# A change to a kernel

A Trainium2 kernel in raw Bass. Each change is traced through the code before it is run; then its result is given, and at the end why.

## The inputs

From the reference program:

~~~python
D_MODEL = 2048
BATCH = 1
SEQ = 256
DEPTH = 1
EPS = 1e-6
HEAD_DIM = 128
GLA_HEADS = 4
GLA_DK = 64
GLA_DV = 128
GLA_GATE_RANK = 16
GLA_TAU = 16.0
GLA_CHUNK = 64
DIL_HEADS = 12
DIL_PATTERNS = ((128, 1), (512, 4), (2048, 16))
ROPE_THETA = 500000.0
ROPE_DIM = HEAD_DIM // 4
MASK_VALUE = -1e30
PEER_HEADS = 8
PEER_NKEYS = 128
PEER_NEXPERTS = PEER_NKEYS * PEER_NKEYS
PEER_QDIM = 256
PEER_TOPK = 16
PEER_TOKEN_BLOCK = 128
GLA_QK_W = GLA_HEADS * GLA_DK
GLA_V_W = GLA_HEADS * GLA_DV
DIL_W = DIL_HEADS * HEAD_DIM
MIX_W = GLA_V_W + DIL_W
IN_SPLITS = (GLA_QK_W, GLA_QK_W, GLA_V_W, GLA_GATE_RANK, GLA_GATE_RANK, GLA_V_W, DIL_W, DIL_W, DIL_W)
IN_W = sum(IN_SPLITS)
MEM_LEN = 256
MIX_W_2 = D_MODEL
LRU_W = MIX_W_2 // 4
LRU_BLOCKS = 4
LRU_CONV = 4
LRU_C = 8.0
ML_W = 3 * MIX_W_2 // 8
ML_HEADS = 4
ML_DH = ML_W // ML_HEADS
ML_QKV_BLOCK = 4
ML_CONV = 4
ML_CHUNK = 128
MO_W = MIX_W_2 - LRU_W - ML_W
MO_HEADS = 6
MO_DH = MO_W // MO_HEADS
MOBA_BLOCK = 256
XA_DH = 128
def setup_inputs(seed=0):
    out = dict(first_inputs(seed))
    for name, value in second_inputs(seed + 1).items():
        if name != "x":
            out[name + "_2"] = value
    return out
def setup_inputs(seed=0):
    import zlib
    import numpy as np
    out = dict(_drawn_inputs(seed))
    spreads = {}
    factors = {'gla_bias_f': 2.737,
     'gla_out_g': 3.418,
     'q_norm_g': 5.546,
     'k_norm_g': 5.154,
     'mix_norm_g_2': 2.759,
     'lru_conv_b_2': 2.798,
     'lru_ba_2': 23.104,
     'lru_bx_2': 8.0,
     'ml_conv_b_2': 5.744,
     'ml_bi_2': 64.0,
     'ml_norm_g_2': 8.0,
     'xa_norm_g_2': 8.0,
     'mem_norm_g_2': 8.0,
     'final_norm_g_2': 7.48}
    for name, (base, spread) in spreads.items():
        noise = np.random.default_rng([zlib.crc32(name.encode()), seed]).standard_normal(out[name].shape)
        drawn = base * np.exp(spread * noise) if base else spread * noise
        out[name] = jnp.asarray(drawn.astype(out[name].dtype))
    for name, factor in factors.items():
        out[name] = (out[name] * factor).astype(out[name].dtype)
    return out
~~~

## The kernel

This version passes the check below. Parts that the changes do not touch are left out, as marked.

~~~python
import math
from contextlib import ExitStack
import numpy as np
import concourse.bass as bass
from concourse import mybir
F32 = mybir.dt.float32
F32R = mybir.dt.float32r
U32 = mybir.dt.uint32
I32 = mybir.dt.int32
ALU = mybir.AluOpType
ACT = mybir.ActivationFunctionType
AX = mybir.AxisListType
P = 128
D = 2048
T = 256
NT = T // P
KC = D // P
EPS = 1e-6
LN_EPS = 1e-5
NEG = -1e30
GLA_H, GLA_DK, GLA_DV, GLA_RANK, GLA_CHUNK, GLA_TAU = 4, 64, 128, 16, 64, 16.0
DIL_H, HD = 12, 128
ROPE = 32
HALF = ROPE // 2
PATTERNS = ((128, 1), (512, 4), (2048, 16))
PEER_H, PEER_K, PEER_TOP = 8, 128, 16
LRU_W, ML_W, MO_W = 512, 768, 768
# ... lines 28 to 50 left out
    count = sum(((np.abs(q // d - k // d) <= w // (2 * d)) & (q % d == k % d)).astype(int) for w, d in PATTERNS)
# ... lines 52 to 65 left out
    return np.ascontiguousarray(b.reshape(MO_H, NT, P, T).transpose(2, 0, 1, 3), dtype=np.float32).reshape(P, -1)
def pack(parts):
    at, n = {}, 0
    for name, a in parts.items():
        at[name] = (n, a.shape[1])
        n += a.shape[1]
    return np.ascontiguousarray(np.concatenate(list(parts.values()), axis=1)), at
def shaped(ap, *dims):
    if len(dims) == 1:
        return ap
    names = "abcd"[:len(dims)]
    return ap.rearrange(f"p ({' '.join(names)}) -> p {' '.join(names)}", **dict(zip(names, dims)))
GATE_M = 72
FIRST_CONSTS = P + 5 * KC
class Area:
    def __init__(self, *aps):
        self.aps = list(aps)
        self.used = [0] * len(aps)
    def take(self, *dims, parts=P):
        n = int(np.prod(dims))
        for i, ap in enumerate(self.aps):
            if self.used[i] + n <= ap.shape[1]:
                at = self.used[i]
                self.used[i] += n
                return shaped(ap[0:parts, at:at + n], *dims)
        raise ValueError(f"no room for {dims}")
class Chain:
    def __init__(self, eng, sem, count=0):
        self.eng, self.sem, self.count = eng, sem, count
# ... lines 95 to 98 left out
class Program:
    def __init__(self, nc, ctx, ins, out, where):
        self.nc, self.ctx, self.ins, self.out, self.where = nc, ctx, ins, out, where
        self.chunks = self.used = self.groups = 0
# ... lines 103 to 110 left out
        self.act_r = self.rounded("act_r", KC * T)
        self.mix_t = self.sb("mix_t", KC * T)
        self.mix_r = self.rounded("mix_r", KC * T)
# ... lines 114 to 118 left out
        self.sums = self.sb("sums", NT * 4 + 2)
        self.work = self.sb("work", 6144)
        self.work_r = self.rounded("work_r", 6144)
        self.banks = [ctx.enter_context(nc.psum_tensor(f"bank{i}", [P, 512], F32)) for i in range(8)]
        self.x3 = shaped(self.x[:, :], NT, D)
        self.act3 = shaped(self.act_t[:, :], KC, T)
# ... lines 125 to 130 left out
        self.squared, self.square_count = self.lasting_sem("squared"), 0
# ... lines 132 to 138 left out
    def sb(self, name, n):
        return self.ctx.enter_context(self.nc.sbuf_tensor(name, [P, n], F32))
    def rounded(self, name, n):
        return self.nc.alloc_sbuf_tensor_at(name, [P, n], F32R, offset=self.nc.sbuf_base - 4 * n)
    def lasting_sem(self, name):
        return self.ctx.enter_context(self.nc.semaphore(name))
    def sem(self, name):
        self.stage_sems.append(self.nc.alloc_semaphore(name=name))
        return self.stage_sems[-1]
# ... lines 148 to 152 left out
            def _(pool):
                for a in starts:
                    b = a
                    while b in nums:
                        b += 1
                    pool.sem_clear(range(a, b))
# ... lines 159 to 162 left out
        at = NT * 4
        act.activation(self.sums[:, at:at + 1], self.c("ones")[:, 0:1], ACT.Sqrt)
    def load_exp(self, act):
        at = NT * 4 + 1
        act.activation(self.sums[:, at:at + 1], self.c("ones")[:, 0:1], ACT.Exp)
    def c(self, name, *dims):
        at, n = self.where[name]
        return shaped(self.const[:, at:at + n], *(dims or (n,)))
DEEP = 2
SLOTS = 16 // DEEP
PER_TICK = 4 // DEEP
AHEAD = 3
class Job:
    def __init__(self, w, kind, dest, act, m=P, keep=None, add=False, deep=None):
        self.w, self.kind, self.dest, self.act, self.m, self.add = w, kind, dest, act, m, add
        self.keep = keep or m
        self.blocks, _, _, self.cols = w.shape
        self.groups = self.cols // m if kind == "feat" else NT
        self.deep = deep or DEEP
        self.chunks = KC // self.deep
        self.add_waits = ()
        self.taken_beside = self.squared_beside = False
        self.scale = None
        if kind == "fold":
            self.blocks, self.chunks = 4, 4 // self.deep
# ... lines 188 to 191 left out
class Chunk:
    def __init__(self, job, b, s):
        self.job, self.b, self.s = job, b, s
        self.opening, self.completing = s == 0, s == job.chunks - 1
        self.needs = []
class Stream:
    def __init__(self, k, order, banks=range(8), late_banks=None):
        self.k, self.chunks, self.taken, self.started = k, [], {}, 0
        open_blocks, turn = {}, 0
# ... lines 201 to 226 left out
    def at(self, job, b, s=0):
        return next(p for p, c in enumerate(self.chunks) if c.job is job and c.b == b and c.s == s)
    def load(self, sp, p):
        c = self.chunks[p]
        if c.load_wait is not None:
            sp.wait_ge(*c.load_wait)
        src = c.job.w[0] if c.job.kind == "fold" else c.job.w[c.b]
        deep = c.job.deep
        at = deep * (c.b * c.job.chunks + c.s if c.job.kind == "fold" else c.s)
# ... lines 236 to 243 stand in the diff
        self.load, self.scalar, self.vector, self.tensor, self.pool = [], [], [], [], []
    def runner(self, eng, programs):
# ... lines 246 to 255 left out
def project(k, stream, name, splits=(), upcoming=None, beside=None, junk=None):
    nc = k.nc
    beside = beside or Beside()
    chunks = stream.chunks
    act_high, act_low = k.sem(name + "_act_high"), k.sem(name + "_act_low")
    plain = lambda ap: ap.bitcast(F32)
    def high(c):
        return k.pieces_r[:, SLOTS + c.slot, 0:c.job.deep * c.job.cols]
    def low(c):
# ... lines 265 to 272 left out
    def split_high(act, n):
        src, hi, lo = splits[n]
        act.activation(hi, src, ACT.Copy).then_inc(act_high, 1)
    def split_low(dve, n):
        src, hi, lo = splits[n]
# ... lines 278 to 300 left out
    with nc.Block() as block:
        @block.sync
        def _(sp):
            at, rest = beside.runner(sp, beside.load)
            for p in range(len(chunks)):
                at_tick(at, p - AHEAD * PER_TICK)
                if p >= stream.started:
                    stream.load(sp, p)
            rest(len(chunks) // PER_TICK - AHEAD)
            if upcoming is not None:
                upcoming.start(sp)
        if beside.pool:
            @block.gpsimd
            def _(pool):
                at, rest = beside.runner(pool, beside.pool)
                rest(0)
# ... lines 317 to 357 left out
        def _(pe):
            at, rest = beside.runner(pe, beside.tensor)
            for p, c in enumerate(chunks):
# ... lines 361 to 367 left out
                for q in range(job.deep):
                    if q % 4 == 0 and q // 4 < len(parts_at(p)):
                        pe.wait_ge(act_low, parts_at(p)[q // 4] + 1)
                    for g, i in enumerate(c.banks):
                        if c.opening and q == 0 and c.bank_waits[g] is not None:
# ... lines 373 to 383 left out
                        if q == job.deep - 1 and c.completing:
                            m.then_inc(k.group_done, 1)
# ... lines 386 to 448 stand in the diff
        self.h3 = shaped(h[:, 0:NT * H_W], NT, H_W)
        self.gd_t = h[0:32, NT * H_W:NT * H_W + T]
        area = Area(h[:, NT * H_W + T:])
# ... lines 452 to 456 left out
        self.ms1, self.sd1, self.rstd1 = (area.take(NT) for _ in range(3))
        area = Area(x[:, :])
# ... lines 459 to 462 left out
        area = Area(w[:, :])
        self.keep = area.take(2, NT, GLA_H, P)
# ... lines 465 to 467 left out
        self.turned = shaped(w[:, 0:2048], 2 * DIL_G, T)
# ... lines 469 to 471 left out
        self.mix_r, self.act_r = shaped(k.mix_r[:, :], KC, T), shaped(k.act_r[:, :], KC, T)
        area = Area(w[:, 5120:5632])
        self.ms, self.sd = area.take(NT), area.take(NT)
# ... lines 475 to 480 left out
def norm1_beside(k, mem, beside, stream, name="norm1"):
    B, gain, ins = k.banks, k.c("norm1_g"), k.ins
    x_hi, x_lo = shaped(k.mix_r[:, :], KC, T), shaped(k.act_r[:, :], KC, T)
    junk = shaped(k.h[:, 0:NT * D], NT, 4, 512)
    ident_in, const_in, x_turned, x_high, x_low, squared_act, squared_dve, own, meaned, rooted, inverted = (
# ... lines 486 to 493 left out
    def load(sp):
        yield -AHEAD
        sp.dma_start(k.const[:, 0:FIRST_CONSTS], ins["consts"][:, 0:FIRST_CONSTS]).then_inc(ident_in, 16)
        for b in range(4):
            if b == 2:
                yield TICKS[b]
            sp.dma_start(k.x3[:, :, cols(b)], x_rows[:, :, cols(b)]).then_inc(x_in[b], 16)
        yield -AHEAD + 4
        sp.dma_start(k.const[:, FIRST_CONSTS:], ins["consts"][:, FIRST_CONSTS:]).then_inc(const_in, 16)
# ... lines 503 to 558 left out
        stream.chunks[n].needs = [(x_low, KC // 2 * (n + 1))]
    return const_in
def gla_beside(k, mem, beside, const_in, gates_in, qk_in, v_in, r_in, name="gla"):
    ins, B = k.ins, dict(zip(range(4, 8), k.banks[4:8]))
    h3, gd_t, up, bias, out_g = mem.h3, mem.gd_t, mem.up, mem.bias, mem.out_g
    la, tmp, grow, k_end, keep, q_t, k_t = mem.la, mem.tmp, mem.grow, mem.k_end, mem.keep, mem.q_t, mem.k_t
    state, decay, stats = mem.state, mem.decay, mem.stats
    q_in, k_in, y = grow, la, tmp
    S = lambda n: k.sem(f"{name}_{n}")
    arrived, cleared, summed = S("arrived"), S("cleared"), S("summed")
    logits, sized, exped, logged = (S(n) for n in ("logits", "sized", "exped", "logged"))
    la_ready, sums, tails, tails_out, exp_done, dec_done, q_done, k_done, ke_done = (S(n) for n in (
        "la_ready", "sums", "tails", "tails_out", "exp_done", "dec_done", "q_done", "k_done", "ke_done"))
    q_turned, q_out, k_turned, k_out, scores, kept, incs, states, o_done, o_sq, o_ms, o_sd, y_done, silu_done, y_turned, y_high, y_low = (
        S(n) for n in ("q_turned", "q_out", "k_turned", "k_out", "scores", "kept", "incs", "states", "o_done",
                       "o_sq", "o_ms", "o_sd", "y_done", "silu_done", "y_turned", "y_high", "y_low"))
# ... lines 575 to 581 left out
    def load(sp):
        yield 0
        sp.dma_start(up, ins["gla_up"]).then_inc(arrived, 16)
        sp.dma_start(bias, ins["gla_rows"][:, 0:512]).then_inc(arrived, 16)
        sp.dma_start(out_g, ins["gla_rows"][:, 512:1024]).then_inc(arrived, 16)
# ... lines 587 to 615 left out
        for bank, src, turned in ((4, q_in, q_turned), (6, k_in, k_turned)):
# ... lines 617 to 808 left out
DIL_G = 4
# ... lines 810 to 813 left out
def rotate_beside(k, mem, beside, blocks_in, name="rotate"):
    h3, gains, ss, sd, rs, rot = mem.h3, mem.gains, mem.qk_ss, mem.qk_sd, mem.qk_rs, mem.rot
    arrived, squared, meaned, rooted, rotated = (k.sem(f"{name}_{n}") for n in ("arrived", "squared", "meaned", "rooted", "rotated"))
    cos, sin = k.c("cos", NT, HALF), k.c("sin", NT, HALF)
    at = lambda n: (H_QD, H_KD)[n % 2] + n // 2 * 512
    def load(sp):
        yield 0
        sp.dma_start(gains, shaped(k.ins["qk_gain"], 2, HD)).then_inc(arrived, 16)
    def scalar(act):
        for n, tick in enumerate(QK_TICKS):
            yield tick
            act.wait_ge(*blocks_in[n])
            for i in range(QK_HEADS):
                t, j = divmod(i, DIL_G)
                act.activation(mem.qk_junk[:, i, :], h3[:, t, at(n) + j * HD:at(n) + (j + 1) * HD], ACT.Square,
                               accum_out=ss[:, n, i:i + 1]).then_inc(squared, 1)
            act.wait_ge(meaned, n + 1)
            act.activation(sd[:, n, :], rs[:, n, :], ACT.Sqrt).then_inc(rooted, 1)
# ... lines 832 to 860 left out
def dilated_beside(k, mem, beside, rotated, v_in, gla_low, in_ended, name="dilated"):
# ... lines 862 to 864 left out
    S = lambda n: k.sem(f"{name}_{n}")
    qk_turned, qk_taken, scored, biased, topped, exped, inverted, divided, turned, taken, mixed, stored, high, low = (S(n) for n in (
        "qk_turned", "qk_taken", "scored", "biased", "topped", "exped", "inverted", "divided", "turned", "taken", "mixed",
        "stored", "high", "low"))
    flat = lambda ap: ap.rearrange("p a b -> p (a b)")
    at = lambda n: (H_QD, H_KD)[n % 2] + n // 2 * 512
    GROUPS = DIL_H // DIL_G
    LAST = DIL_H - DIL_G
# ... lines 873 to 1001 left out
def norm2_beside(k, mem, beside, stream, out1, rstd, name="norm2"):
    B, gain = k.banks, k.c("norm2_g")
    turned, taken_act, taken_dve, own, meaned, rooted, inverted = (k.sem(f"{name}_{n}") for n in (
        "turned", "taken_act", "taken_dve", "own", "meaned", "rooted", "inverted"))
# ... lines 1006 to 1020 left out
    def scalar(act):
        for b, tick in enumerate(TICKS):
            yield tick
            if b == 3:
                act.wait_ge(meaned, 1)
                act.activation(mem.sd, mem.ms, ACT.Sqrt).then_inc(rooted, 1)
            act.wait_ge(turned, 2 * b + 1)
            for kc in (4 * b, 4 * b + 1):
                act.activation(k.act3[:, kc, :], turn_at(kc), ACT.Copy, scale=gain[:, kc:kc + 1]).then_inc(taken_act, 1)
# ... lines 1030 to 1045 left out
def first_block(k, from_act, residual, rstd):
    ins = k.ins
    mem = FirstMemory(k)
    gates = Job(ins["w_in_gates"], "feat", lambda b, g: mem.gd_t, from_act, m=GATE_M, keep=32, deep=KC // 2)
# ... lines 1050 to 1053 left out
        at = slice(n * s, n * s + n)
        return (mem.gla_hi[:, at, :], mem.gla_lo[:, at, :]) if at.start < GLA_H else (mem.out_hi(at), mem.out_lo(at))
    gla.scale = dil.scale = mem.rstd1
    out1 = Job(ins["w_out"], "tok", residual, mixed, add=True)
    order = [c for job in (gates, gla, dil) for c in job.in_order()] + out1.in_pairs()
    stream = Stream(k, order, banks=range(4), late_banks={(id(out1), 2): (4, 5), (id(out1), 3): (6, 7)})
    beside = Beside()
    const_in = norm1_beside(k, mem, beside, stream)
    gla_turned, gla_low = gla_beside(k, mem, beside, const_in, stream.out(gates, 0), *(stream.out(gla, b) for b in range(3)))
    squared, rotated = rotate_beside(k, mem, beside, [stream.out(dil, 3 * g + c) for g in range(DIL_H // DIL_G) for c in range(2)])
    last = stream.chunks[stream.at(dil, dil.blocks - 1, dil.chunks - 1)]
    low, stored = dilated_beside(k, mem, beside, rotated, [stream.out(dil, 3 * g + 2) for g in range(DIL_H // DIL_G)], gla_low,
                         (k.group_done, last.before + NT))
    x_back = k.sem("x_back")
    query_in = [k.sem(f"query_in{i}") for i in range(3)]
    keys_in, gain_in = k.sem("keys_in"), k.sem("gain_in")
    def load(sp):
# ... lines 1071 to 1085 left out
        stream.chunks[stream.at(out1, 0, s)].needs = [need]
# ... lines 1087 to 1098 left out
def query_piece(k, room, kc):
    half = KC // 2
    if room < 2:
        at = k.h[:, room * 4096 + kc // half * 2048:room * 4096 + kc // half * 2048 + 2048]
    else:
        at = k.h[:, 10240:12288] if kc >= half else k.mem_kv[:, :]
    return shaped(at, half, 2 * PEER_K)
def load_query(sp, k, head, loaded):
    w = k.ins["w_query"][head] if head < PEER_H else k.ins["xa_wkv"][head - PEER_H]
    room, _ = query_room(head)
# ... lines 1109 to 1115 stand in the diff
    query_there = lambda head: (query_in[query_room(head)[0]], 32 * query_room(head)[1])
    keys = shaped(k.h[:, 8192:10240], 2 * PEER_H, PEER_K)
    gain = k.h[:, 10240:12288]
    q_t = shaped(k.h[:, 12288:13312], 2, 2, T)
    xn = shaped(k.mix_t[:, :], NT, D)
# ... lines 1121 to 1125 left out
    mem = shaped(k.h[:, 8192:12288], NT, D)
    act_rows = shaped(k.act_t[:, :], NT, D)
    area = Area(k.work[:, :])
# ... lines 1129 to 1133 left out
    diag = area.take(2, P)
    coef = area.take(2, K)
    gates = area.take(2, K)
# ... lines 1137 to 1147 left out
    low, total, inv = area.take(2, 1), area.take(2, 1), area.take(2, 1)
    dots = area.take(2, K)
    gelu = area.take(2, K)
    S = lambda n: k.sem(f"{name}_{n}")
    query_done, query_out, scored, stored, staged_done = S("query_done"), S("query_out"), S("scored"), S("stored"), S("staged")
    first_query, first_out, first_scored, first_staged = (S(n) for n in ("first_query", "first_out", "first_scored", "first_staged"))
    selected, gated, gates_ready, own, act_own = (S(n) for n in ("selected", "gated", "gates_ready", "own", "act_own"))
    dotted, added, diag_ready, acc_out, gained = (S(n) for n in ("dotted", "added", "diag_ready", "acc_out", "gained"))
# ... lines 1156 to 1161 stand in the diff
            sp.wait_ge(gained, NT)
            load_query(sp, k, 2, query_in)
            for head in range(3, PEER_H):
                sp.wait_ge(query_done, query_before(head) + 1)
                load_query(sp, k, head, query_in)
            sp.wait_ge(scored, PEER_H)
            sp.dma_start(mem, ins["mem"].rearrange("(t p) d -> p t d", p=P)).then_inc(mem_in, 16)
# ... lines 1169 to 1174 stand in the diff
                bank = B[4 + p]
                if parts[0] == 0:
                    pe.wait_ge(*query_there(head))
                    if of_memory:
                        pe.wait_ge(query_out, head - 1)
                        pe.wait_ge(mem_out, TURNS)
# ... lines 1181 to 1230 left out
            pe.wait_ge(keys_in, 16)
            first_score(0)
            first_tokens(1, 0, B[5][:, 0:P], range(6, KC)).then_inc(first_query, 1)
# ... lines 1234 to 1244 left out
            for n in range(UNITS):
                for j in range(K):
                    if n < PEER_H - 2:
                        query(n + 2, n % 2, [j])
                    if n == PEER_H + 1 and j % 2 == 0:
# ... lines 1250 to 1255 stand in the diff
        @block.scalar
        def _(act):
            flat = lambda a: a.rearrange("p a b -> p (a b)")
            step = Chain(act, act_own)
            def take_query(head, p):
                act.wait_ge(query_done, head + 1)
                act.activation(flat(q_t[:, p, :, :]), B[4 + p][:, :], ACT.Copy).then_inc(query_out, 1)
            def stage(n, p):
                if n >= 2:
                    act.wait_ge(selected, n - 1)
                if n < PEER_H:
                    act.wait_ge(scored, n + 1)
                    act.activation(flat(staged[:, p, :, :]), B[6 + p][:, 0:256], ACT.Copy, scale=rstd[:, 0:1]).then_inc(staged_done, 1)
                    act.activation(later[:, n, :], B[6 + p][:, 256:512], ACT.Copy, scale=rstd[:, 1:2]).then_inc(stored, 1)
# ... lines 1270 to 1272 left out
                act.activation(flat(staged[:, p, :, :]), later[:, n - PEER_H, :], ACT.Copy).then_inc(staged_done, 1)
# ... lines 1274 to 1297 left out
            for c in range(2):
                act.wait_ge(first_scored, c + 1)
                act.activation(staged[:, 0, c, :], B[6 + c][:, 0:PEER_K], ACT.Copy, scale=rstd[:, 0:1]).then_inc(staged_done if c else first_staged, 1)
            act.wait_ge(query_done, 1)
            act.activation(q_t[:, 0, :, P:2 * P], shaped(B[0][:, 0:2 * P], 2, P), ACT.Copy).then_inc(query_out, 1)
            act.wait_ge(scored, 1)
            act.activation(later[:, 0, :], B[1][:, 0:2 * PEER_K], ACT.Copy, scale=rstd[:, 1:2]).then_inc(stored, 1)
            take_query(1, 1)
            gate(0, 0)
            for n in range(UNITS):
# ... lines 1308 to 1310 left out
                for j in range(K):
                    weigh(n, j)
                    if n == PEER_H - 1 and j == 4:
                        act.wait_ge(mem_in, 16)
                        for t in range(NT):
                            act.activation(act_rows[:, t, :], mem[:, t, :], ACT.Square, accum_out=mem_ms[:, t:t + 1]).then_inc(mem_squared, 1)
                    if n == PEER_H and j == 4:
                        act.wait_ge(mem_meaned, 1)
# ... lines 1319 to 1324 stand in the diff
                        for e in range(2):
                            kc = 2 * g + e
                            m = act.activation(k.act3[:, kc, :], B[4 + g % 4][:, e * T:(e + 1) * T], ACT.Copy,
                                               scale=k.c("mem_g")[:, kc:kc + 1])
                        m.then_inc(mem_out, 1)
# ... lines 1330 to 1335 left out
        def _(pool):
            for n in range(UNITS):
                pool.wait_ge(selected, n + 1)
                for j in range(K):
                    d = n * K + j
                    if d >= DEPTH:
                        pool.wait_ge(added, d - DEPTH + 1)
                    pool.nop(nofuse=True)
                    pool.indirect_dma_start(slots[:, d % DEPTH, :, :].rearrange("p a b -> p (a b)"), None, ins["peer_rows"],
                                            bass.IndirectOffsetOnAxis(ap=rows[:, n % 2, j:j + 1], axis=0)) \
                        .then_inc(row_in[d % DEPTH], 16)
        @block.vector
        def _(dve):
# ... lines 1349 to 1398 left out
            def take_sums(t):
                dve.wait_ge(added, (t + 1) * PEER_H * K)
                for c in range(4):
                    dst = k.x3[:, t, c * 512:(c + 1) * 512]
                    dve.tensor_tensor(dst, B[c][:, :], dst, ALU.add).then_inc(acc_out, 1)
# ... lines 1404 to 1406 left out
            for n in range(UNITS):
                p, t = n % 2, n // PEER_H
                pieces = select(n + 1, 1 - p) if n + 1 < UNITS else iter(())
                for j in range(K):
# ... lines 1411 to 1416 left out
                    if n == PEER_H - 1 and j == 12:
                        dve.wait_ge(mem_squared, NT)
                        dve.tensor_scalar(mem_rstd, mem_ms, 1.0 / D, EPS, ALU.mult, ALU.add).then_inc(mem_meaned, 1)
                    if n == PEER_H and j == 12:
                        dve.wait_ge(mem_rooted, 1)
                        dve.reciprocal(mem_ms, mem_sd).then_inc(mem_own, 1)
# ... lines 1423 to 1433 stand in the diff
def conv(dve, step, out, x, w, b, chunks, done):
    for c in chunks:
# ... lines 1436 to 1445 left out
class SecondMemory:
    def __init__(self, k):
# ... lines 1448 to 1451 left out
        area = Area(x[:, :])
        self.xc, self.gate_i, self.a, self.th = (area.take(CH, T) for _ in range(4))
        area = Area(w[:, :])
# ... lines 1455 to 1465 left out
        self.gates_t = area.take(T, parts=8)
# ... lines 1467 to 1482 left out
        self.oz = shaped(h[:, S_ML_OZ:S_ML_OZ + NT * 2 * ML_W], NT, 2 * ML_W)
# ... lines 1484 to 1508 left out
    def load(sp):
        yield 0
        sp.dma_start(par, ins["lru_cols"]).then_inc(arrived, 16)
        sp.dma_start(wa, ins["lru_wa"]).then_inc(arrived, 16)
        sp.dma_start(wx, ins["lru_wx"]).then_inc(arrived, 16)
# ... lines 1514 to 1553 left out
    def tensor(pe):
        yield 9
        pe.wait_ge(conv_done, 2)
        pe.wait_ge(arrived, 48)
        pe.wait_ge(sums_out, 1)
        for c in range(CH):
            for g, w in enumerate((wa, wx)):
                m = pe.matmul(B[c][:, g * T:(g + 1) * T], w[:, c, :], xc[:, c, :], start=True, stop=True)
            m.then_inc(gates_in, 1)
# ... lines 1563 to 1620 left out
    def load(sp):
        yield 0
        sp.dma_start(mem.ml_cols, ins["ml_cols"]).then_inc(arrived, 16)
        sp.dma_start(blk_w, ins["ml_qkv"]).then_inc(arrived, 16)
        sp.dma_start(bias, ins["ml_rows"][:, 0:8]).then_inc(arrived, 16)
        yield 18
        sp.wait_ge(lru_gates_out, 8)
        sp.dma_start(norm_g, ins["ml_rows"][:, 8:8 + ML_W]).then_inc(norm_in, 16)
# ... lines 1629 to 1988 left out
    def scalar(act):
        yield 47
        act.wait_ge(lru_done, 1)
        act.wait_ge(num_free, 3)
        act.activation(mem.lru_hi, mem.lru_z, ACT.Copy).then_inc(high, 1)
    def vector(dve):
        yield 47
        dve.wait_ge(high, 1)
        dve.tensor_tensor(mem.lru_lo, mem.lru_z, mem.lru_hi.bitcast(F32), ALU.subtract).then_inc(low, 1)
# ... lines 1998 to 2011 left out
    def load(sp):
        for h in range(MO_H):
            yield 44 + h
            sp.wait_ge(ml_done, NT)
            sp.dma_start(flat(alibi[:, h, :, :]), ins["alibi"][:, h * NT * T:(h + 1) * NT * T]).then_inc(arrived, 16)
# ... lines 2017 to 2115 left out
def residual_beside(k, beside, away, ml_done, back):
    def load(sp):
        for i in range(8):
            yield 50 + i
            sp.wait_ge(ml_done, NT)
            at = slice(i * 512, (i + 1) * 512)
            sp.dma_start(k.x[:, at], away[:, at]).then_inc(back, 16)
    beside.load.append(load)
def last_norm(k, gain, arrived, name="final"):
# ... lines 2125 to 2127 left out
    ms, sd, inv = area.take(NT), area.take(NT), area.take(NT)
    meaned, rooted, own, done, stored = (k.sem(f"{name}_{n}") for n in ("meaned", "rooted", "own", "done", "stored"))
    parts = [(t, slice(e * D // 2, (e + 1) * D // 2)) for t in range(NT) for e in range(2)]
    with nc.Block() as block:
        @block.sync
        def _(sp):
            for n, (t, cols) in enumerate(parts):
                sp.wait_ge(done, n + 1)
                sp.dma_start(k.out[t * P:(t + 1) * P, cols], y[:, t, cols]).then_inc(stored, 16)
            sp.wait_ge(stored, 16 * len(parts))
        @block.scalar
        def _(act):
            act.wait_ge(meaned, 1)
            act.activation(sd, inv, ACT.Sqrt).then_inc(rooted, 1)
        @block.vector
        def _(dve):
            dve.wait_ge(k.squared, k.square_count)
            dve.tensor_reduce(ms, k.sums3, AX.X, ALU.add).then_inc(own, 1)
            dve.wait_ge(own, 1)
            dve.tensor_scalar(inv, ms, 1.0 / D, EPS, ALU.mult, ALU.add).then_inc(meaned, 1)
            dve.wait_ge(rooted, 1)
            dve.reciprocal(inv, sd).then_inc(own, 1)
            dve.wait_ge(own, 2)
            dve.wait_ge(arrived, 16)
            for t, cols in parts:
                dve.scalar_tensor_tensor(y[:, t, cols], k.x3[:, t, cols], inv[:, t:t + 1], gain[:, cols], ALU.mult, ALU.mult).then_inc(done, 1)
def build(nc, ins, out, where):
    with ExitStack() as ctx:
        k = Program(nc, ctx, ins, out, where)
# ... lines 2157 to 2169 stand in the diff
        area = Area(k.h[:, S_SPARE + 64:S_ML_U])
        self.ms, self.sd, self.scale = (area.take(NT) for _ in range(3))
        self.top, self.den = area.take(XA_H, NT), area.take(2, XA_H, NT)
        self.q = shaped(k.h[:, 0:XA_H * T], XA_H, T)
        self.s_sb, self.p_sb, self.pt_sb = mem.mo_s, mem.mo_p, mem.mo_pt
        self.junk = shaped(k.h[:, S_MO_Q + MO_H * T:S_MO_Q + MO_H * T + NT * D], NT, 4, 512)
        self.hi = shaped(k.h_r[:, S_MO_V:S_MO_V + XA_H * T], XA_H, T)
        self.lo = shaped(k.h_r[:, S_MO_V - XA_H * T - 1024:S_MO_V - 1024], XA_H, T)
        self.gain = k.work[:, 512:512 + D]
def memory_beside(k, room, beside, stream, out2, mem_q, mem_out, name="xa"):
# ... lines 2180 to 2183 left out
    gain = k.c("xa_g")
    s_sb, p_sb, pt_sb, top, den = room.s_sb, room.p_sb, room.pt_sb, room.top, room.den
    S = lambda n: k.sem(f"{name}_{n}")
    x_turned, x_high, x_low, squared, summed, meaned, rooted, inverted, scale_done = (S(n) for n in (
        "x_turned", "x_high", "x_low", "squared", "summed", "meaned", "rooted", "inverted", "scale_done"))
    scored, biased, topped, exped, inv_done, divided, turned, taken, mixed, high, low, gain_in = (S(n) for n in (
# ... lines 2190 to 2196 left out
    def load(sp):
        yield at(4)
        last = stream.chunks[stream.at(out2, 3, out2.chunks - 1)]
        sp.wait_ge(k.group_done, last.before + NT)
        sp.dma_start(room.gain, k.ins["final_row"]).then_inc(gain_in, 16)
# ... lines 2202 to 2217 left out
        def turn(h):
            pe.wait_ge(divided, 2 * h + 2)
            if h >= 1:
                pe.wait_ge(taken, h)
            for t in range(NT):
                for s in range(NT):
                    m = pe.transpose(B[6][:, s * T + t * P:s * T + (t + 1) * P], p_sb[:, h % 2, t, s * P:(s + 1) * P], k.c("ident"))
            m.then_inc(turned, 1)
# ... lines 2226 to 2274 left out
        def take(h):
            act.wait_ge(turned, h + 1)
            if h >= 2:
                act.wait_ge(mixed, h - 1)
            act.activation(flat(pt_sb[:, h % 2, :, :]), B[6][:, :], ACT.Copy).then_inc(taken, 1)
# ... lines 2280 to 2380 left out
    beside.load.append(load)
    beside.tensor.append(tensor)
    beside.scalar.append(scalar)
    beside.vector.append(vector)
# ... lines 2385 to 2400 stand in the diff
            return mem.lru_hi[:, at, :], mem.lru_lo[:, at, :]
        at = slice(at.start - 4, at.stop - 4)
        return mem.rest_hi[:, at, :], mem.rest_lo[:, at, :]
    out2 = Job(ins["w_out_2"], "tok", residual, mixed, add=True)
    out2.squared_beside = True
    room = MemoryRoom(k, mem)
    mem_q = Job(ins["xa_wq"], "feat", lambda b, g: room.q[:, b, :], from_act, deep=KC // 2)
    mem_q.taken_beside = True
    mem_out = Job(ins["xa_wo"], "fold", residual, lambda s, n: (room.hi[:, n * s:n * s + n, :], room.lo[:, n * s:n * s + n, :]), add=True)
    order = [c for job in (gates, lru, ml_u, ml_oz, mo_v, mo) for c in job.in_order()] + out2.in_pairs()
    order += [(mem_q, h, s) for h, s in ((0, 0), (1, 0), (0, 1), (1, 1), (2, 0), (2, 1), (3, 0), (3, 1))]
# ... lines 2412 to 2422 stand in the diff
                                             stream.out(ml_oz, 2), lru_gates_out, a_done)
    lru_low = lru_split_beside(k, mem, beside, lru_done, num_free)
    mo_low = moba_beside(k, mem, beside, *([stream.out(mo, 3 * n + i) for n in range(2)] for i in range(3)), stream.out(mo_v, 1),
                         ml_done, ml_low)
    residual_beside(k, beside, away, ml_done, back)
    for e in range(2):
        for s, needs in enumerate(([(lru_low, 1)], [(ml_low, 2)], [(ml_low, 3), (mo_low, 1)], [(mo_low, 2)])):
# ... lines 2430 to 2436 stand in the diff
def blocks_of(w, cols):
    kk, n = w.shape
# ... lines 2439 to 2445 left out
def lay_out(i):
# ... lines 2447 to 2471 left out
    half = MO_W // 2
    mo = [cut(n) for n in (7, 8, 10)]
# ... lines 2474 to 2498 left out
def kernel(**inputs):
# ... lines 2500 to 2503 left out
    ins = {name: nc.dram_tensor(f"in_{name}_dram", a.shape, mybir.dt.from_np(a.dtype), kind="ExternalInput").ap()
# ... lines 2505 to 2509 left out
~~~

## The check

Each version is built for the chip and then run in the instruction-level simulator with its race detector on. The run must end, and the outputs must be finite and agree with the reference within bounds. A version can fail by a data race, a semaphore race, a deadlock, NaN or inf, wrong values, a read of memory that it has not written, or a refusal by the build. The simulator fills memory that was never written with NaN and refuses most reads of bytes that still belong to an earlier tile.

## Change 1, to the kernel above

~~~diff
--- before.py
+++ after.py
@@ -236,8 +236,8 @@
         dst = shaped(self.k.pieces[:, c.slot, 0:deep * c.job.cols], deep, c.job.cols)
         sp.dma_start(dst, src[:, at:at + deep, :]).then_inc(self.k.loaded[c.slot], 16)
         self.started = p + 1
-    def start(self, sp):
-        for p in range(min(SLOTS, len(self.chunks))):
+    def start(self, sp, count=SLOTS):
+        for p in range(min(count, len(self.chunks))):
             self.load(sp, p)
 class Beside:
     def __init__(self):
@@ -386,63 +386,71 @@
                         elif q == job.deep - 1 and g == job.groups - 1:
                             m.then_inc(k.slot_used, 1)
             rest(len(chunks) // PER_TICK)
-def normalise(k, name, src3, gain, dst3, upcoming=None, late=None):
-    nc = k.nc
-    xs = shaped(k.mix_t[:, :], NT, D)
-    area = Area(k.work[:, :])
-    ms, sd, rstd = area.take(NT), area.take(NT), area.take(NT)
-    squared, meaned, rooted = k.sem(name + "_squared"), k.sem(name + "_meaned"), k.sem(name + "_rooted")
-    inverted, scaled, turned = k.sem(name + "_inverted"), k.sem(name + "_scaled"), k.sem(name + "_turned")
-    own_squared, scaled_act = k.sem(name + "_own_squared"), k.sem(name + "_scaled_act")
-    out_act, out_dve = k.sem(name + "_out_act"), k.sem(name + "_out_dve")
-    half = lambda e: slice(e * D // 2, (e + 1) * D // 2)
-    with nc.Block() as block:
-        @block.sync
-        def _(sp):
-            if upcoming is not None:
-                upcoming.start(sp)
-            if late is not None:
-                late(sp)
-        @block.scalar
-        def _(act):
-            act.activation(xs[:, 0, :], src3[:, 0, :], ACT.Square, accum_out=ms[:, 0:1]).then_inc(squared, 1)
-            act.wait_ge(meaned, 1)
-            act.activation(sd[:, :], rstd[:, :], ACT.Sqrt).then_inc(rooted, 1)
-            act.wait_ge(inverted, 1)
-            for e in range(2):
-                act.activation(xs[:, 0, half(e)], src3[:, 0, half(e)], ACT.Copy, scale=ms[:, 0:1]).then_inc(scaled_act, 1)
-            for kc in range(0, KC, 2):
-                act.wait_ge(turned, kc + 1)
-                act.activation(dst3[:, kc, :], k.banks[kc % 8][:, 0:T], ACT.Copy, scale=gain[:, kc:kc + 1]) \
-                   .then_inc(out_act, 1)
-        @block.vector
-        def _(dve):
-            dve.tensor_tensor_reduce(xs[:, 1, :], src3[:, 1, :], src3[:, 1, :], 1.0, 0.0, ALU.mult, ALU.add, ms[:, 1:2]) \
-               .then_inc(own_squared, 1)
-            dve.wait_ge(squared, 1)
-            dve.wait_ge(own_squared, 1)
-            dve.tensor_scalar(rstd[:, :], ms[:, :], 1.0 / D, EPS, ALU.mult, ALU.add).then_inc(meaned, 1)
-            dve.wait_ge(rooted, 1)
-            dve.reciprocal(ms[:, :], sd[:, :]).then_inc(inverted, 1)
-            dve.wait_ge(inverted, 1)
-            for e in range(2):
-                dve.tensor_scalar(xs[:, 1, half(e)], src3[:, 1, half(e)], ms[:, 1:2], None, ALU.mult).then_inc(scaled, 1)
-            for kc in range(1, KC, 2):
-                dve.wait_ge(turned, kc + 1)
-                dve.tensor_scalar(dst3[:, kc, :], k.banks[kc % 8][:, 0:T], gain[:, kc:kc + 1], None, ALU.mult) \
-                   .then_inc(out_dve, 1)
-        @block.tensor
-        def _(pe):
-            for kc in range(KC):
-                if kc % (KC // 2) == 0:
-                    pe.wait_ge(scaled_act, kc // (KC // 2) + 1)
-                    pe.wait_ge(scaled, kc // (KC // 2) + 1)
-                if kc >= 8:
-                    pe.wait_ge(out_dve if kc % 2 else out_act, (kc - 8) // 2 + 1)
-                for t in range(NT):
-                    ins = pe.transpose(k.banks[kc % 8][:, t * P:(t + 1) * P], xs[:, t, kc * P:(kc + 1) * P],
-                                       k.c("ident"))
-                ins.then_inc(turned, 1)
+class MixNorm:
+    def __init__(self, k):
+        col = lambda i: k.sums[:, i:i + 1]
+        self.sum0, self.mean0, self.sd0, self.rstd0, self.half_a, self.half_b, self.sum1, self.mean1 = (col(i) for i in range(8))
+        self.sd1, self.rstd1 = self.half_a, self.half_b
+        self.diag = [k.h[:, 12288 + t * P:12288 + (t + 1) * P] for t in range(NT)]
+        self.hi, self.lo = shaped(k.act_r[:, :], KC, T), shaped(k.mix_r[:, :], KC, T)
+        self.junk = shaped(k.h[:, S_ML_OZ:S_ML_OZ + 2048], 2, 1024)
+        self.gain, self.banks = k.c("mix_g"), k.banks[4:8]
+    def turned_at(self, kc):
+        return self.banks[kc // 4][:, kc % 4 * P:(kc % 4 + 1) * P]
+    def turn(self, k, pe, t, g):
+        for kc in range(4 * g, 4 * g + 4):
+            m = pe.matmul(self.turned_at(kc), k.x3[:, t, kc * P:(kc + 1) * P], self.diag[t], start=True, stop=True)
+        return m
+    def take_high(self, act, t, kc):
+        return act.activation(self.hi[:, kc, t * P:(t + 1) * P], self.turned_at(kc), ACT.Copy, scale=self.gain[:, kc:kc + 1])
+    def take_low(self, dve, t, kc):
+        at = slice(t * P, (t + 1) * P)
+        return dve.scalar_tensor_tensor(self.lo[:, kc, at], self.turned_at(kc), self.gain[:, kc:kc + 1],
+                                        self.hi[:, kc, at].bitcast(F32), ALU.mult, ALU.subtract)
+def mix_norm_beside(k, norm, beside, stream, away, spilled, name="norm_mix"):
+    half_squared, meaned, rooted, inverted, diag_ready, turned, high, low, own = (k.sem(f"{name}_{n}") for n in (
+        "half_squared", "meaned", "rooted", "inverted", "diag_ready", "turned", "high", "low", "own"))
+    half = lambda e: k.x3[:, 1, e * 1024:(e + 1) * 1024]
+    def load(sp):
+        yield 0
+        sp.wait_ge(turned, 4)
+        sp.dma_start(away, k.x[:, :]).then_inc(spilled, 16)
+    def scalar(act):
+        yield -AHEAD
+        act.activation(norm.junk[:, 0, :], half(0), ACT.Square, accum_out=norm.half_a).then_inc(half_squared, 1)
+        act.wait_ge(meaned, 1)
+        act.activation(norm.sd1, norm.mean1, ACT.Sqrt).then_inc(rooted, 1)
+        yield -AHEAD + 1
+        for kc in range(KC):
+            act.wait_ge(turned, kc // 4 + 1)
+            norm.take_high(act, 1, kc).then_inc(high, 1)
+    def vector(dve):
+        yield -AHEAD
+        dve.tensor_tensor_reduce(norm.junk[:, 1, :], half(1), half(1), 1.0, 0.0, ALU.mult, ALU.add, norm.half_b).then_inc(own, 1)
+        dve.wait_ge(own, 1)
+        dve.wait_ge(half_squared, 1)
+        dve.tensor_tensor(norm.sum1, norm.half_a, norm.half_b, ALU.add).then_inc(own, 1)
+        dve.wait_ge(own, 2)
+        dve.tensor_scalar(norm.mean1, norm.sum1, 1.0 / D, EPS, ALU.mult, ALU.add).then_inc(meaned, 1)
+        dve.wait_ge(rooted, 1)
+        dve.reciprocal(norm.rstd1, norm.sd1).then_inc(inverted, 1)
+        dve.wait_ge(inverted, 1)
+        dve.tensor_scalar(norm.diag[1], k.c("ident"), norm.rstd1, None, ALU.mult).then_inc(diag_ready, 1)
+        yield -AHEAD + 1
+        for kc in range(KC):
+            dve.wait_ge(high, kc + 1)
+            norm.take_low(dve, 1, kc).then_inc(low, 1)
+    def tensor(pe):
+        yield 0
+        pe.wait_ge(diag_ready, 1)
+        for g in range(4):
+            norm.turn(k, pe, 1, g).then_inc(turned, 1)
+    beside.load.append(load)
+    beside.tensor.append(tensor)
+    beside.scalar.append(scalar)
+    beside.vector.append(vector)
+    for n in range(2):
+        stream.chunks[n].needs = [(low, KC // 2 * (n + 1))]
 class FirstMemory:
     def __init__(self, k):
         h, x, w = k.h, k.x, k.work
@@ -1109,7 +1117,7 @@
     half = KC // 2
     for kc in (0, half):
         sp.dma_start(query_piece(k, room, kc), w[:, kc:kc + half, :]).then_inc(loaded[room], 16)
-def peer(k, query_in, keys_in, gain_in, rstd, name="peer"):
+def peer(k, query_in, keys_in, gain_in, rstd, norm, upcoming, name="peer"):
     nc, ins, B = k.nc, k.ins, k.banks
     UNITS, K, DEPTH = NT * PEER_H, PEER_TOP, 4
     wq = lambda head, kc: query_piece(k, query_room(head)[0], kc)[:, kc % (KC // 2), :]
@@ -1156,6 +1164,9 @@
     mem_in, mem_squared, mem_meaned, mem_rooted, mem_own, mem_scaled, mem_turned, mem_out = (S(n) for n in (
         "mem_in", "mem_squared", "mem_meaned", "mem_rooted", "mem_own", "mem_scaled", "mem_turned", "mem_out"))
     row_in = [S(f"row_in{i}") for i in range(DEPTH)]
+    norm_squared, norm_meaned, norm_rooted, norm_inverted, norm_diag, norm_turned, norm_high, norm_low = (S(n) for n in (
+        "norm_squared", "norm_meaned", "norm_rooted", "norm_inverted", "norm_diag", "norm_turned", "norm_high", "norm_low"))
+    LAST, NORM_AT = UNITS - 1, (8, 10, 12, 14)
     with nc.Block() as block:
         @block.sync
         def _(sp):
@@ -1169,6 +1180,10 @@
             for head in range(KV0, KV1):
                 sp.wait_ge(query_done, query_before(head) + 1)
                 load_query(sp, k, head, query_in)
+            for i in range(DEPTH):
+                sp.wait_ge(row_in[i], 16 * (UNITS * K // DEPTH))
+            sp.wait_ge(added, UNITS * K - 2)
+            upcoming.start(sp, SLOTS // 2)
         @block.tensor
         def _(pe):
             def query(head, p, parts, of_memory=False):
@@ -1250,6 +1265,9 @@
                         turn_memory(j // 2)
                     if 0 <= n - PEER_H - 2 < KV1 - KV0:
                         query(n - 2, n % 2, [j], of_memory=True)
+                    if n == LAST and j in NORM_AT:
+                        pe.wait_ge(norm_diag, 1)
+                        norm.turn(k, pe, 0, NORM_AT.index(j)).then_inc(norm_turned, 1)
                     add_row(n, j)
                 if n < PEER_H - 2:
                     score(n + 2, n % 2)
@@ -1319,6 +1337,20 @@
                         act.activation(mem_sd, mem_rstd, ACT.Sqrt).then_inc(mem_rooted, 1)
                     if j == GATE_AT and n + 1 < UNITS:
                         gate(n + 1, 1 - p)
+                    if n == LAST and j == 1:
+                        act.wait_ge(acc_out, 4)
+                        act.activation(act_rows[:, 0, :], k.x3[:, 0, :], ACT.Square, accum_out=norm.sum0).then_inc(norm_squared, 1)
+                    if n == LAST and j == 3:
+                        act.wait_ge(norm_meaned, 1)
+                        act.activation(norm.sd0, norm.mean0, ACT.Sqrt).then_inc(norm_rooted, 1)
+                    if n == LAST and j == 6:
+                        act.wait_ge(norm_inverted, 1)
+                        act.activation(norm.diag[0], k.c("ident"), ACT.Copy, scale=norm.rstd0).then_inc(norm_diag, 1)
+                    if n == LAST and j - 1 in NORM_AT:
+                        g = NORM_AT.index(j - 1)
+                        act.wait_ge(norm_turned, g + 1)
+                        for kc in range(4 * g, 4 * g + 4):
+                            norm.take_high(act, 0, kc).then_inc(norm_high, 1)
                     if n == PEER_H + 1 and j % 2 == 1:
                         g = j // 2
                         act.wait_ge(mem_turned, g + 1)
@@ -1423,11 +1455,25 @@
                         dve.wait_ge(mem_own, 1)
                         for m in range(NT):
                             dve.tensor_scalar(mem[:, m, :], mem[:, m, :], mem_ms[:, m:m + 1], None, ALU.mult).then_inc(mem_scaled, 1)
+                    if n == LAST and j == 3:
+                        dve.wait_ge(norm_squared, 1)
+                        dve.tensor_scalar(norm.mean0, norm.sum0, 1.0 / D, EPS, ALU.mult, ALU.add).then_inc(norm_meaned, 1)
+                    if n == LAST and j == 6:
+                        dve.wait_ge(norm_rooted, 1)
+                        dve.reciprocal(norm.rstd0, norm.sd0).then_inc(norm_inverted, 1)
+                    if n == LAST and j in (12, 14):
+                        for kc in range(2 * j - 24, 2 * j - 20):
+                            dve.wait_ge(norm_high, kc + 1)
+                            norm.take_low(dve, 0, kc).then_inc(norm_low, 1)
                     d = n * K + j
                     row = slots[:, d % DEPTH, 0, :]
                     dve.wait_ge(row_in[d % DEPTH], 16 * (d // DEPTH + 1))
                     dve.tensor_tensor_reduce(row, row, xn[:, t, :], 1.0, 0.0, ALU.mult, ALU.add, dots[:, p, j:j + 1]) \
                        .then_inc(dotted, 1)
+            dve.wait_ge(dotted, UNITS * K)
+            for kc in range(KC // 2, KC):
+                dve.wait_ge(norm_high, kc + 1)
+                norm.take_low(dve, 0, kc).then_inc(norm_low, 1)
             take_sums(1)
 S_LRU_Z, S_LRU_X, S_SPARE, S_ML_U, S_MO_Q, S_MO_K, S_MO_Z, S_ML_OZ, S_MO_V = 0, 1024, 2048, 2560, 4096, 5632, 7168, 8704, 11776
 LOG1P_TERMS = 8
@@ -2157,13 +2203,14 @@
         act_lo = shaped(k.act_r[:, :], KC, T)
         mix_hi = shaped(k.mix_r[:, :], KC, T)
         from_act = lambda s, n=4: (mix_hi[:, n * s:n * s + n, :], act_lo[:, n * s:n * s + n, :])
-        split_act = [(k.act3[:, 4 * s:4 * s + 4, :], *from_act(s, 4)) for s in range(4)]
         residual = lambda b, g: k.x3[:, g, b * 512:(b + 1) * 512]
         rstd = k.work[:, 6142:6144]
         query_in, keys_in, gain_in = first_block(k, from_act, residual, rstd)
-        peer(k, query_in, keys_in, gain_in, rstd)
+        norm = MixNorm(k)
+        jobs, stream = second_stream(k, norm, from_act, residual)
+        peer(k, query_in, keys_in, gain_in, rstd, norm, stream)
         k.recycle()
-        gain, gain_in = second_block(k, split_act, from_act, residual)
+        gain, gain_in = second_block(k, norm, jobs, stream)
         last_norm(k, gain, gain_in)
 class MemoryRoom:
     def __init__(self, k, mem):
@@ -2385,16 +2432,17 @@
     for n, need in ((0, (x_low, KC // 2)), (2, (x_low, KC)), (8, (low, 2)), (11, (low, 4))):
         stream.chunks[first + n].needs = [need]
     return gain_in
-def second_block(k, split_act, from_act, residual):
+def second_stream(k, norm, from_act, residual):
     ins = k.ins
     mem = SecondMemory(k)
+    from_mix = lambda s, n=4: (norm.hi[:, n * s:n * s + n, :], norm.lo[:, n * s:n * s + n, :])
     feat = lambda at: lambda b, g: k.h[:, at(b) + g * T:at(b) + (g + 1) * T]
-    gates = Job(ins["w_in_ml_gates"], "feat", lambda b, g: mem.gates_t, from_act, m=GATE_M, keep=8, deep=KC // 2)
-    lru = Job(ins["w_in_lru"], "feat", feat(lambda b: (S_LRU_X, S_LRU_Z)[b]), from_act)
-    ml_u = Job(ins["w_in_ml_u"], "feat", feat(lambda b: S_ML_U + b * 3 * T), from_act)
-    ml_oz = Job(ins["w_in_ml_oz"], "tok", lambda b, g: mem.oz[:, g, b * 512:(b + 1) * 512], from_act)
-    mo_v = Job(ins["w_in_mo_v"], "tok", lambda b, g: mem.mo_v[:, g, b * 384:(b + 1) * 384], from_act)
-    mo = Job(ins["w_in_mo"], "feat", feat(lambda b: (S_MO_Q, S_MO_K, S_MO_Z)[b % 3] + b // 3 * 3 * T), from_act)
+    gates = Job(ins["w_in_ml_gates"], "feat", lambda b, g: mem.gates_t, from_mix, m=GATE_M, keep=8, deep=KC // 2)
+    lru = Job(ins["w_in_lru"], "feat", feat(lambda b: (S_LRU_X, S_LRU_Z)[b]), from_mix)
+    ml_u = Job(ins["w_in_ml_u"], "feat", feat(lambda b: S_ML_U + b * 3 * T), from_mix)
+    ml_oz = Job(ins["w_in_ml_oz"], "tok", lambda b, g: mem.oz[:, g, b * 512:(b + 1) * 512], from_mix)
+    mo_v = Job(ins["w_in_mo_v"], "tok", lambda b, g: mem.mo_v[:, g, b * 384:(b + 1) * 384], from_mix)
+    mo = Job(ins["w_in_mo"], "feat", feat(lambda b: (S_MO_Q, S_MO_K, S_MO_Z)[b % 3] + b // 3 * 3 * T), from_mix)
     def mixed(s, n):
         at = slice(n * s, n * s + n)
         if at.start < 4:
@@ -2412,11 +2460,13 @@
     order += [(mem_out, b, 0) for b in range(3)] + [(mem_out, b, 1) for b in range(3)] + [(mem_out, 3, s) for s in range(2)]
     stream = Stream(k, order, banks=range(4), late_banks={(id(out2), 2): (4, 5), (id(out2), 3): (6, 7),
                                                           (id(mem_out), 2): (4, 5), (id(mem_out), 3): (6, 7)})
+    return (mem, room, gates, lru, ml_u, ml_oz, mo_v, mo, out2, mem_q, mem_out), stream
+def second_block(k, norm, jobs, stream):
+    mem, room, gates, lru, ml_u, ml_oz, mo_v, mo, out2, mem_q, mem_out = jobs
     away = k.nc.dram_tensor("residual_away", [P, NT * D], F32).ap()
     beside = Beside()
     spilled, back = k.sem("residual_spilled"), k.sem("residual_back")
-    normalise(k, "norm_mix", k.x3, k.c("mix_g"), k.act3, upcoming=stream,
-              late=lambda sp: sp.dma_start(away, k.x[:, :]).then_inc(spilled, 16))
+    mix_norm_beside(k, norm, beside, stream, away, spilled)
     a_done = k.sem("ml_a_done")
     lru_gates_out, lru_done = lru_beside(k, mem, beside, stream.out(lru, 0), stream.out(lru, 1), spilled, a_done)
     ml_done, num_free, ml_low = mlstm_beside(k, mem, beside, stream.out(gates, 0), [stream.out(ml_u, b) for b in range(2)],
@@ -2430,7 +2480,7 @@
             stream.chunks[stream.at(out2, e, s * PER_TICK)].needs = needs
     out2.add_waits = [(back, 16 * 8)]
     gain_in = memory_beside(k, room, beside, stream, out2, mem_q, mem_out)
-    project(k, stream, "in2", split_act, beside=beside, junk=room.junk)
+    project(k, stream, "in2", beside=beside, junk=room.junk)
     return room.gain, gain_in
 def padded(w, n):
     return np.pad(w, ((0, 0), (0, n - w.shape[1])))
~~~

### Trace

1. The diff in order.
- `start(self, sp, count=SLOTS)` loads a chosen number of chunks.
- `normalise` is removed with its block and semaphores. `MixNorm` is added: `k.sums` columns 0-7, two diagonals at `k.h` 12288:12544, hi in `act_r`, lo in `mix_r`, banks 4-7, junk at `S_ML_OZ`.
- `mix_norm_beside` normalises token half t=1 inside the second projection.
- `peer` normalises t=0 in unit 15 on three engines, then SP starts 4 chunks.
- `build` makes the second stream before `peer`. `second_stream` holds the jobs with `from_mix`, and `second_block` keeps the rest.
- `project(k, stream, "in2", ...)` loses `split_act`.

2. Is the early stream legal? `second_stream` builds memory views, jobs and a `Stream`. The printed lines there allocate no semaphore. `residual_spilled` and `residual_back` stay in `second_block`, after `k.recycle()`. No `Stream` is made in `peer`, so the counters the constructor continues (`k.chunks`, `k.used`, `k.groups`) hold the values they held before. `k.loaded` is used across stages already. The constructor's own lines are left out.

3. SP tail in `peer`. `row_in[i]` must reach `16 * (256 // 4)` = 1024, its final value: 64 gathers of 16 each. `added` must reach 254, so d = 252 (slot 0) and d = 253 (slot 1) are consumed. If the gather slots share memory with the pieces, as these waits suggest, a gather row takes 4096 floats (2 by 2048), as much as four pieces of 2 by 512. Four chunks would then fit in gather slots 0 and 1, and slots 2 and 3 (d = 254, 255) lie elsewhere. The layout line is left out, but under that reading the waits suffice. Gates pieces are 8 by 72 = 576 floats, below 1024. `started` becomes 4, and `project` loads p = 4 onward through `if p >= stream.started`.

4. Could unit 15 deadlock? ACT at j=1 needs `acc_out` 4, which `take_sums(0)` gives after 128 additions. Its call is among the left-out lines, but the reuse of banks 0-3 for t=1 requires it well before unit 15.
- DVE j=3 waits `norm_squared` (ACT j=1) and gives `norm_meaned`. ACT j=3 gives `norm_rooted`.
- DVE j=6 waits that and gives `norm_inverted`. ACT j=6 writes the diagonal.
- PE j=8 waits `norm_diag` and turns g=0. ACT j=9 takes kc 0-3. PE j=14 and ACT j=15 are the last pair.
- DVE j=12 waits high 1..4 (ACT j=9) and j=14 waits high 5..8 (ACT j=11). The tail waits up to 16 (ACT j=15).
Every wait points at an earlier or equal j. At the equal ones (j=3, j=6) DVE acts before its dot of that j, while `weigh` stands before ACT's step. DVE j=3 needs only ACT j=1, and DVE j=6 only ACT j=3. With `weigh(n, j)` depending on dot j the chain is acyclic. Its body is left out.

5. Is `mix_r` overwritten while `xn` is live? They share bytes. `lo[:, kc]` starts at column 256·kc, so kc 0-7 is columns 0-2047, which is `xn[:, 0, :]`, last dotted in unit 7. kc 8-15 is `xn[:, 1, :]`, live until d = 255. `range(2 * j - 24, 2 * j - 20)` gives 0..3 at j=12 and 4..7 at j=14. The upper half follows `dve.wait_ge(dotted, UNITS * K)`, and that line closes it.

6. Is `act_t` free in unit 15? `act_rows[:, 0, :]` and `hi` overwrite the turned memory. Memory queries run for `0 <= n - 10 < KV1 - KV0` with `query(n - 2, ...)`. Four KV blocks end at n=13. ACT must drain those banks before reuse, through `query_done`; the exact line is hidden. The square's junk precedes `hi` through squared, inverted, diag and turned, a full chain. `q_t` at 12288 was last scored for head 7, so diag[0] lands on dead bytes. `mem` ends at 12288 and does not touch it.

7. PSUM legality. `matmul(turned_at, x3 slice, diag)` is x transposed times a diagonal, 128 by 128, fp32, and four fill 512 columns, one bank. Each has `start=True`; a later one clears bits, not data, and nothing accumulates, so the Trainium skill's PSUM page leaves the earlier columns intact. `take_low` has one PSUM tensor input, with `hi` in SBUF and the gain a pointer scalar: legal. PE fills bank 5 only while bank 4 is read.

8. Do ACT and DVE meet in one bank? In `mix_norm_beside`, DVE waits `high >= kc + 1` and reads bank 4 at kc=0 while ACT may read kc=1 of the same bank. Only `turned` gates ACT, so nothing holds it back. The tail of `peer` has the same shape in bank 7. Both sides are reads of PSUM, so no value can be stale by ordering. The Trainium skill's PSUM page nevertheless counts concurrent reads by ScalarE and VectorE of one bank and quadrant as a collision on silicon. Whether the simulator's detector reports two reads cannot be settled from the printed lines. This stays open as the main risk.

9. `k.sums` columns. `sd1` reuses `half_a`, written after `meaned`, which follows the sum that read it. `rstd1` reuses `half_b`, written after `rooted`. DVE's own reads wait on `own` 1, `own` 2 and `inverted`. The table-warming columns are 8 and 9, untouched. `final` reads the sums much later.

10. The beside's ticks. ACT and DVE start at -AHEAD. PE waits `diag_ready` at tick 0 before chunk 0. ACT's second part waits `turned`, which PE gives without needing any weight split. SP's tick 0 waits `turned` 4 and then spills x; by then `diag[1]` has followed both squares and PE has read all of t=1, and x is final. `lru_beside` receives `spilled` as before.

11. Chunks 0 and 1 are the gates (8 deep). Their needs are low 8 and 16, covering t=1; t=0 lows completed in the earlier block. Later jobs follow chunk 1 on PE, so both halves stand. diag[1] and the junk lie in the `mo_v` and `ml_oz` regions, evacuated only after those matmuls. Later users of banks 4-7 follow low 16 by PE order after chunk 1.

12. `from_mix` matches hi in `act_r` and lo in `mix_r`; `mem_q` keeps `from_act`. With `splits` empty, `parts_at` has nothing to wait for, and `needs` does that work.

13. Weighing. Ordering, counts and aliasing close on printed lines. The riskiest new writes, `lo` over `xn`, close on the `dotted` wait; the early weight load rests on `sp.wait_ge(added, UNITS * K - 2)`. The remaining doubt is the shared-bank reads of step 8, which change no value, plus hidden layouts. The forecast is a pass, with a bank conflict as the first alternative.

Verdict before the run: it passes the check (chance of passing: 66 in 100).

### Result

The version failed with a data race.

~~~text
PsumBankConflict: PSUM bank conflict (core 0): DVE READ(bank4) and the earlier Activation READ(bank4) both use PSUM bank 4, partitions 0-31, and nothing orders them: the earlier instruction is Activation instruction #1158 and engine DVE is only synchronized with Activation instructions through #1155.
Prior Instruction I-7628 : ACT Activation out=[dt.float32r@act_r_50_set+768:[[4096, 128], [1, 128]]] in=[dt.float32@bank4_set+384:[[512, 128], [1, 128]], 0, dt.float32@const_set+163:[[3010, 128], [1, 1]], 0] func=ActivationFunctionType.Copy  update:S[peer_norm_high]++1
Current Instruction I-10516 : DVE TensorScalarPtr wait:S[peer_norm_high]>=1 out=[dt.float32r@mix_r_51_set:[[4096, 128], [1, 128]]] in=[dt.float32@bank4_set:[[512, 128], [1, 128]], dt.float32@const_set+160:[[3010, 128], [1, 1]], dt.float32@act_r_50_set:[[4096, 128], [1, 128]]] op0=AluOpType.mult reverse0=False op1=AluOpType.subtract reverse1=False apply_transpose=False is_tensor_scalar_addr=False is_scalar_tensor_tensor=True is_tensor_tensor_scan=False negate_second_output=False  update:S[peer_norm_low]++1
~~~

## Trying a fix

Step 8 names this fault: `peer_norm_high` at 1 releases DVE's kc=0 read of bank 4, while ACT's kc=3 read (column 384, #1158) is ordered by nothing, DVE knowing only #1155. All three `take_low` loops should wait until ACT has finished the bank.

~~~diff
--- before.py
+++ after.py
@@ -439,5 +439,5 @@
         yield -AHEAD + 1
         for kc in range(KC):
-            dve.wait_ge(high, kc + 1)
+            dve.wait_ge(high, 4 * (kc // 4 + 1))
             norm.take_low(dve, 1, kc).then_inc(low, 1)
     def tensor(pe):
@@ -1464,5 +1464,5 @@
                     if n == LAST and j in (12, 14):
                         for kc in range(2 * j - 24, 2 * j - 20):
-                            dve.wait_ge(norm_high, kc + 1)
+                            dve.wait_ge(norm_high, 4 * (kc // 4 + 1))
                             norm.take_low(dve, 0, kc).then_inc(norm_low, 1)
                     d = n * K + j
@@ -1473,5 +1473,5 @@
             dve.wait_ge(dotted, UNITS * K)
             for kc in range(KC // 2, KC):
-                dve.wait_ge(norm_high, kc + 1)
+                dve.wait_ge(norm_high, 4 * (kc // 4 + 1))
                 norm.take_low(dve, 0, kc).then_inc(norm_low, 1)
             take_sums(1)
~~~

DVE enters banks 4, 5, 6 and 7 only at counts 4, 8, 12 and 16, when ACT's four reads of that bank are done. Each loop's largest count is unchanged and ACT's copies wait only on `turned`, so no new waiting cycle arises. The semaphores' totals and the memory use stay the same. What remains is a fault behind the first one, in the unseen layouts or in the second projection; a pass is likelier than not. Chance of passing: 77 in 100.

The patched version failed with a data race.

~~~text
RaceCondition: Single-core race (core 0)
WRITE(h) without proper synchronization with prior op WRITE(h) which is Pool instruction #263, but this WRITE is only synchronized with Pool instructions through #261.
Prior Instruction I-10971 :  PL Memset out=[dt.float32@h_set+11776:[[13312, 128], [1, 1024]]] mode=Const constant=0  update:S[ml_cleared]++1
Current Instruction I-11675 : DVE TensorScalarPtr wait:S[norm_mix_inverted]>=1 out=[dt.float32@h_set+12416:[[13312, 128], [1, 128]]] in=[dt.float32@const_set:[[3010, 128], [1, 128]], dt.float32@sums_set+5:[[10, 128], [1, 1]]] op0=AluOpType.mult reverse0=False op1=AluOpType.bypass reverse1=False apply_transpose=False is_tensor_scalar_addr=False is_scalar_tensor_tensor=False is_tensor_tensor_scan=False negate_second_output=False  update:S[norm_mix_diag_ready]++1
~~~

### A second try, on top of the first

The bank conflict is gone; a fault that it hid now shows. A Pool memset clears `h` 11776:12800 (1024 columns from `S_MO_V`) and raises `ml_cleared`. The change's `self.diag` puts t=1 at 12288 + 128 = 12416, so DVE's 128-column write ends at 12544, inside that range. DVE knows Pool through #261; the memset is #263. Pool's besides start without waiting for ticks, and `normalise` no longer runs in a block before them. Either write could win, spoiling diagonal or zeros. `diag[1]` needs columns outside the cleared range. `junk[:, 0, :]` at `S_ML_OZ` (8704:9728) serves: its only norm writer is ACT's square, whose `half_squared` DVE awaits before the diagonal. `diag[0]` is used in `peer`, an earlier block, and stays.

~~~diff
--- before.py
+++ after.py
@@ -392,5 +392,5 @@
         self.sum0, self.mean0, self.sd0, self.rstd0, self.half_a, self.half_b, self.sum1, self.mean1 = (col(i) for i in range(8))
         self.sd1, self.rstd1 = self.half_a, self.half_b
-        self.diag = [k.h[:, 12288 + t * P:12288 + (t + 1) * P] for t in range(NT)]
+        self.diag = [k.h[:, at:at + P] for at in (12288, S_ML_OZ)]
         self.hi, self.lo = shaped(k.act_r[:, :], KC, T), shaped(k.mix_r[:, :], KC, T)
         self.junk = shaped(k.h[:, S_ML_OZ:S_ML_OZ + 2048], 2, 1024)
~~~

The diagonal for t=1 moves to 8704:8832, clear of 11776:12800. ACT's square of the first half finishes before DVE writes it, and the `ml_oz` results follow PE's reads of it, since the gates' chunks come after the turns. No count or space total changes. The remaining risk is another early write by a left-out beside, into these columns or into other memory that the new normalisation shares, and later code not yet reached. Chance of passing: 77 in 100.

The patched version passed the check.

The passing run confirms both repairs together, under the check; the patched version was not run on a chip. The three bank waits were tested only as a set. The patch cures both faults and gives up DVE's overlap with ACT inside a bank, keeping it between banks. "Pool's besides start without waiting for ticks" rests on the left-out runner. No further place to mend shows in the printed lines.

## Why change 1 failed

Two engines that access one bank and quadrant at the same time collide, reads included, by the Trainium skill's PSUM page. `normalise` gave each bank one reader: even kc went to Activation, odd kc to DVE. A chip would be harmed if the reads overlap: `PSUM_COLLISION`, status 1004, and wrong data for the readers.

The second fault's rule: two engines' writes to the same bytes need an order. `normalise` kept its work out of `k.h`, in a block before Pool's.

The trace in hindsight. Step 8 found the shape in `mix_norm_beside` and the tail of `peer`, then left open whether the detector reports two reads, and step 13 dismissed them as reads "which change no value". That is false by the PSUM page that step 8 itself cites: colliding readers mostly get wrong data. Step 8 also missed the loop at j=12 and j=14 of unit 15, on banks 4 and 5, where the first run stopped, and for the tail it named only bank 7, though kc 8 to 11 are read from bank 6 under the same wait. An unordered pair that a step has found, and that the page it cites counts as a collision, should have decided the forecast.

Step 11 missed the second fault. It set `diag[1]` against the evacuation of the `mo_v` region alone, and not against Pool, although `if beside.pool:` shows that Pool may be at work in the same block. The clearing line is left out, so the place of `diag[1]` had to stay open. Step 13's "Ordering, counts and aliasing close on printed lines" contradicts step 8 and claims too much for step 11.

Step 7's "PE fills bank 5 only while bank 4 is read" is loose: in `mix_norm_beside` the loop over `g` has no wait between groups, so PE may run on through bank 7. That is harmless, because the banks differ.

To carry over. When two engines take tiles packed several to a PSUM bank, check that each engine's accesses to a bank and quadrant are ordered against all of the other's there, not just on the tile being handed over; two reads collide as well. When work moves into a block that other engines share, check that its use of scratch is ordered against each of their accesses to the same bytes, early clears included.
